# A change to a kernel

A Trainium2 kernel in raw Bass. Each change is traced through the code before it is run; then its result is given, and at the end why.

## The inputs

From the reference program:

~~~python
D_MODEL = 1024
BATCH = 1
SEQ = 256
DEPTH = 2
N_EVEN = (DEPTH + 1) // 2
N_ODD = DEPTH // 2
DN_ALPHA = (2.0 * DEPTH) ** 0.25
DN_BETA = (8.0 * DEPTH) ** -0.25
LN_EPS = 1e-5
NEG = -1e30
Q_BLOCK = 128
GM_WIDTH = D_MODEL // 2
GM_GROUPS = 4
GM_GROUP_DIM = GM_WIDTH // GM_GROUPS
GM_CHUNK = 128
MLA_HEADS = 8
MLA_NOPE = 64
MLA_ROPE = 32
MLA_V = 64
MLA_Q_RANK = D_MODEL // 4
MLA_KV_RANK = D_MODEL // 8
ROPE_BASE = 10000.0
AB_IN = 2 * GM_WIDTH + MLA_Q_RANK + MLA_KV_RANK + MLA_ROPE
AB_MIX = GM_WIDTH + MLA_HEADS * MLA_V
AB_SPLITS = (GM_WIDTH, 2 * GM_WIDTH, 2 * GM_WIDTH + MLA_Q_RANK,
             2 * GM_WIDTH + MLA_Q_RANK + MLA_KV_RANK)
NSA_HEADS = 16
NSA_GROUPS = 2
NSA_HPG = NSA_HEADS // NSA_GROUPS
NSA_DH = 64
NSA_CMP_LEN = 32
NSA_CMP_STRIDE = 16
NSA_CMP_HIDDEN = 256
NSA_SEL_LEN = 64
NSA_TOPK = 8
NSA_SEL_QBLOCK = 64
NSA_WINDOW = 512
NSA_BRANCHES = 3
NSA_KV = NSA_GROUPS * NSA_DH
C_MIX = NSA_HEADS * NSA_DH
NSA_FORCE = 1e4
MOE_GROUPS = 4
def setup_inputs(seed=0):
    out = dict(first_inputs(seed))
    for name, value in second_inputs(seed + 1).items():
        if name != "x":
            out[name + "_2"] = value
    return out
def setup_inputs(seed=0):
    import zlib
    import numpy as np
    out = dict(_drawn_inputs(seed))
    spreads = {}
    factors = {'ab_gm_ln_b': 7.038,
     'ab_mla_q_norm': 5.566,
     'ab_mla_kv_norm': 3.625,
     'c_cmp_pos': 3.972,
     'c_gate_b': 5.108,
     'moe_b_rg': 5.027,
     'moe_b_re': 5.488,
     'norm_mix_2': 7.652,
     'norm_ffn_2': 3.483,
     'attn_q_norm_2': 8.0,
     'attn_k_norm_2': 8.0,
     'moe_b_rg_2': 7.678,
     'moe_b_re_2': 6.547,
     'final_norm_2': 2.834}
    for name, (base, spread) in spreads.items():
        noise = np.random.default_rng([zlib.crc32(name.encode()), seed]).standard_normal(out[name].shape)
        drawn = base * np.exp(spread * noise) if base else spread * noise
        out[name] = __import__('jax').numpy.asarray(drawn.astype(out[name].dtype))
    for name, factor in factors.items():
        out[name] = (out[name] * factor).astype(out[name].dtype)
    return out
~~~

## The kernel

This version passes the check below. Parts that the changes do not touch are left out, as marked.

~~~python
from contextlib import ExitStack
import numpy as np
import concourse.bass as bass
from concourse import mybir
F32 = mybir.dt.float32
I32 = mybir.dt.int32
ALU = mybir.AluOpType
ACT = mybir.ActivationFunctionType
AX = mybir.AxisListType
P = 128
D = 1024
TOK = 256
TT = TOK // P
KC = D // P
# ... lines 15 to 30 left out
LN_EPS, RMS_EPS = 1e-5, 1e-6
CONSTS = 9
class Phase:
    def __init__(self, kind, layer, fn=0):
        self.kind, self.layer, self.fn = kind, layer, fn
        self.slot0 = 0
        self.moe = 0
        self.xt = 0
        self.h = 0
        self.ln = 0
        self.rms = 0
    def slots(self):
        if self.kind == "moe":
            return ROUNDS * moe_slots(self.fn)
        return {"ab": 6, "nsa": 20, "mod": 0, "gqa": 18, "fourier": 2}[self.kind]
def moe_slots(fn):
    return (2 * D * fn * SIDE + fn * D * SIDE) // (P * SLOT)
def build_model(nc, a, out, plan):
    with ExitStack() as ctx:
        def sb(name, shape, dt=F32):
            return ctx.enter_context(nc.sbuf_tensor(name, shape, dt))
        def sem(name):
            return ctx.enter_context(nc.semaphore(name))
        ring = sb("ring", [P, RING, SLOT])
        X = sb("X", [P, TT, D])
        XT = sb("XT", [P, KC, TOK])
        HM = sb("HM", [P, TT, D])
        gain = sb("gain", [P, D])
        shift = sb("shift", [P, D])
        mod = sb("mod", [P, 6 * D])
        mod_rows = sb("mod_rows", [P, 512])
        select = sb("select", [P, 16])
        work = sb("work", [P, 11300])
# ... lines 64 to 68 left out
        before = sb("before", [P, P])
# ... lines 70 to 73 left out
        stat = sb("stat", [P, 64])
        half = sb("half", [P, 64])
        extra_f = sb("extra_f", [P, 4])
        extra_i = sb("extra_i", [1, 4, 2], I32)
        acc = ctx.enter_context(nc.psum_tensor("acc", [P, TT, D], F32))
# ... lines 79 to 94 left out
        ln_used = sem("ln_used")
        var_ready = sem("var_ready")
        rstd_ready = sem("rstd_ready")
        mix_done = sem("mix_done")
        small = sem("small_loaded")
# ... lines 100 to 120 left out
        def bc(v, shape):
            return v.to_broadcast(shape)
# ... lines 123 to 136 left out
        def source(ph):
            return X if ph.kind in ("ab", "nsa") or (ph.kind == "moe" and ph.fn == FN1) else HM
        def by_chunk(v):
            return v[:, :, :].rearrange("p a (k c) -> p (a k) c", c=P)
        def input_wait(eng, ph, t=TT - 1):
# ... lines 142 to 146 left out
        def transpose_tensor(pe, src, ph=None):
# ... lines 148 to 154 left out
        def transpose_scalar(act, n, dst):
            act.wait_ge(xt_ps, 2 * n + 1)
            nc.scalar.copy(dst[:, :, 0:P], by_chunk(pa)).then_inc(xt_ready, 1)
# ... lines 158 to 160 left out
        def gain_pool(pool, n, g, b=None):
            if n:
                pool.wait_ge(ln_used, n)
            if b is None:
                pool.dma_start(gain[:, :], g.partition_broadcast(P)).then_inc(ln_loaded, 32)
                return
            pool.dma_start(gain[:, :], g.partition_broadcast(P)).then_inc(ln_loaded, 16)
            pool.dma_start(shift[:, :], b.partition_broadcast(P)).then_inc(ln_loaded, 16)
        class Tally:
            def __init__(self):
                self.n = 0
            def next(self):
                self.n += 1
                return self.n
        served, awaited, squares = Tally(), Tally(), Tally()
        def pow_pool(pool, cols, eps=None):
            n = served.next()
            pool.wait_ge(var_ready, n)
            x = stat[:, cols]
            if eps is not None:
                nc.gpsimd.tensor_scalar(x, x, eps, None, ALU.add).then_inc(eps_added, 1)
                pool.wait_ge(eps_added, n)
            else:
                pool.sem_inc(eps_added, 1)
            nc.gpsimd.tensor_tensor(x, x, half[:, 0:cols.stop - cols.start], ALU.pow).then_inc(rstd_ready, 1)
# ... lines 186 to 195 stand in the diff
            for t in range(TT):
                if mixed:
                    dve.wait_ge(mix_done, TT * ph.mix + t + 1)
                x = X[:, t, :]
                st, mv = stat[:, 12 * t:12 * t + 12], stat[:, 24 + 2 * t:26 + 2 * t]
# ... lines 201 to 205 left out
                v.tensor_scalar(stat[:, 32 + t:33 + t], mv[:, 1:2], LN_EPS, None, ALU.add).then_inc(var_ready, 1)
                link(v.scalar_tensor_tensor(x, x, mv[:, 0:1], gain[:, :], ALU.subtract, ALU.mult))
                rstd_wait(dve)
                v.scalar_tensor_tensor(x, x, stat[:, 32 + t:33 + t], shift[:, :], ALU.mult, ALU.add).then_inc(h_ready, 1)
                dve.wait_ge(h_ready, TT * ph.lnh + t + 1)
            dve.sem_inc(ln_used, 1)
# ... lines 212 to 221 stand in the diff
                square_scalar(act, X[:, t, :], 32 + t, to)
        def scale_vector(dve, ln, link, which):
            dve.wait_ge(ln_loaded, 32 * (ln + 1))
            link(nc.vector.scalar_tensor_tensor(shift[:, :], mod_of(which + 1), 1.0, gain[:, :], ALU.add, ALU.mult))
        def modulate_vector(dve, link, which, t, h):
            v = nc.vector
            link(v.tensor_tensor(HM[:, t, :], X[:, t, :], shift[:, :], ALU.mult))
            rstd_wait(dve)
            v.scalar_tensor_tensor(HM[:, t, :], HM[:, t, :], stat[:, 32 + t:33 + t], mod_of(which), ALU.mult, ALU.add).then_inc(h_ready, 1)
            dve.wait_ge(h_ready, h)
        def gated_vector(dve, link, which, t, n):
            link(nc.vector.tensor_tensor(HM[:, t, :], acc[:, t, :], mod_of(which)[:, :], ALU.mult))
            nc.vector.tensor_tensor(X[:, t, :], X[:, t, :], HM[:, t, :], ALU.add).then_inc(x_ready, 1)
            dve.wait_ge(x_ready, n)
        def mixed_vector(dve, ph, link):
            nxt = plan[ph.i + 1]
            dve.wait_ge(row_copied, ph.rows0)
            scale_vector(dve, nxt.ln, link, 3)
# ... lines 240 to 243 left out
            dve.sem_inc(ln_used, 1)
        area = Area(work)
# ... lines 246 to 257 left out
        m_t = [area.take(TT, NE) for _ in range(4)]
        m_g = [area.take(TT, NG) for _ in range(3)]
# ... lines 260 to 273 left out
        def router_pool(pool, ph):
# ... lines 275 to 277 left out
            for lo, hi, n in ((0, NG, "g"), (NG, NG + NE, "e")):
                pool.dma_start(wr[:, :, lo:hi], a[f"moe_w_r{n}{s}"][ph.layer].rearrange("(k p) n -> p k n", p=P)).then_inc(wr_loaded, 16)
                pool.dma_start(br[:, lo:hi], a[f"moe_b_r{n}{s}"][ph.layer].partition_broadcast(P)).then_inc(wr_loaded, 16)
# ... lines 281 to 304 left out
        def router_vector(dve, ph, link):
            v = nc.vector
            def first_of(out_, x, m, iv, tmp, n):
                link(v.tensor_tensor(tmp, x, bc(m.unsqueeze(2), [P, TT, n]), ALU.is_equal))
                link(v.scalar_tensor_tensor(tmp, tmp, -64.0, bc(iv.unsqueeze(1), [P, TT, n]), ALU.mult, ALU.add))
                link(v.tensor_reduce(m_s[:, 15, :], tmp, AX.X, ALU.min))
                link(v.tensor_tensor(out_, tmp, bc(m_s[:, 15, :].unsqueeze(2), [P, TT, n]), ALU.is_equal))
            dve.wait_ge(logits_done, ph.moe + 1)
            link(v.tensor_tensor(m_log, pa[:, :, 0:NG + NE], bc(br[:, :].unsqueeze(1), [P, TT, NG + NE]), ALU.add))
# ... lines 314 to 319 left out
            v.tensor_tensor(m_g[1], lg, bc(gmax.unsqueeze(2), [P, TT, NG]), ALU.subtract).then_inc(rexp_in, 1)
            link(v.tensor_scalar(m_g[2], m_g[0], 1.0, -NEG, ALU.subtract, ALU.mult))
            lm, o1, o2, tmp = m_t
            link(v.tensor_tensor(lm.rearrange("p t (g e) -> p t g e", g=NG), le.rearrange("p t (g e) -> p t g e", g=NG),
                                 bc(m_g[2].unsqueeze(3), [P, TT, NG, EPG]), ALU.add))
# ... lines 325 to 337 left out
            link(v.tensor_tensor(o1, o1, bc(w1.unsqueeze(2), [P, TT, NE]), ALU.mult))
            link(v.tensor_tensor(o2, o2, bc(w2.unsqueeze(2), [P, TT, NE]), ALU.mult))
# ... lines 340 to 349 left out
            dve.sem_inc(extra_ready, 1)
# ... lines 351 to 421 left out
        def round_scalar(act, ph, r, t, freed_up, freed_all):
            fn = ph.fn
            act.wait_ge(r["gathered"], t + 1 + START)
            nc.scalar.copy(m_xg[:, 0:4, :], pa[:, 0, :].rearrange("p (k c) -> p k c", c=P)).then_inc(r["xg_copied"], 1)
# ... lines 426 to 428 left out
            nc.scalar.copy(m_yg[:, 0:4, :], pa[:, 0, :].rearrange("p (k c) -> p k c", c=P)).then_inc(r["y_copied"], 1)
        def round_vector(dve, ph, r, t, g, freed_all):
# ... lines 431 to 438 left out
            v.tensor_tensor(one, bc(iota[:, :].unsqueeze(1).unsqueeze(1), shape),
                            bc(m_rank[:, :, ex].unsqueeze(3), shape), ALU.is_equal).then_inc(r["p_ready"], 1)
            dve.wait_ge(r["p_ready"], t + 1 + START)
            dve.wait_ge(r["pwt_ps"], t + START)
            v.tensor_tensor(gated, one, bc(m_w[:, :, ex].unsqueeze(3), shape), ALU.mult).then_inc(r["pw_ready"], 1)
# ... lines 444 to 494 left out
        def moe_other(eng, ph, body, last=False):
# ... lines 496 to 518 left out
        def tables_pool(pool, link):
# ... lines 520 to 522 left out
            g.memset(half[:, :], -0.5).then_inc(consts, 1)
# ... lines 524 to 538 left out
        MODC = 6 * D // 512
        CTXC = 2 * D // 512
        area = Area(work)
        area.at = 8208
        d_cond = area.take(KC, CAP)
        d_raw = area.take(2 * KC)
        d_sel = work[:, 6144:6144 + (MODC + CTXC) * P].rearrange("p (n c) -> p n c", c=P)
        c_mod = work[:, 9200:9200 + 2 * D]
        d_bank = acc[:, 0, 512:D]
        cond_ready, cond_silu = sem("cond_ready"), sem("cond_silu")
        part_copied, row_ps, row_copied, sel_ready = sem("part_copied"), sem("row_ps"), sem("row_copied"), sem("selectors_ready")
        work_free = sem("work_free")
        bias_loaded = sem("bias_loaded")
        rows_moved = [sem(f"rows_moved{i}") for i in range(2)]
        def rows_count(layer, n):
            done = 0
            for l in range(layer + 1):
                for m in range(n % 2, MODC if l < layer else n + 1, 2):
                    done += 32 if l == 0 and m < CTXC else 16
            return done
        def d_part(n, early):
            return work[:, 5120 + n % 2 * 512:5632 + n % 2 * 512] if n >= early else XT[:, 2 * (n % 2):2 * (n % 2) + 2, :].rearrange("p k c -> p (k c)")
        def w_mod_sync(sp, ph, layer):
            w = a["w_mod_2"][layer]
            for n in range(MODC):
                q = ph.slot_mod + n
# ... lines 565 to 576 stand in the diff
            if n == 0:
                pe.wait_ge(cond_silu, layer + 1)
            else:
                pe.wait_ge(part_copied, MODC * layer + n)
# ... lines 581 to 588 left out
        def block_scalar(act, ph, layer, n, early):
# ... lines 590 to 592 left out
            nc.scalar.copy(d_part(n, early), d_bank).then_inc(part_copied, 1)
        def rows_pool(pool, layer, early):
            if layer:
                pool.wait_ge(row_ps, MODC + CTXC)
            pool.dma_start(mod_rows[64:64 + MODC, :], a["b_mod_2"][layer].rearrange("(n c) -> n c", c=512)).then_inc(bias_loaded, 16)
            for n in range(MODC):
                pool.wait_ge(part_copied, MODC * layer + n + 1)
                part = d_part(n, early)
                pool.dma_start(mod_rows[4 * n:4 * n + 4, :], part[0:P:CAP, :]).then_inc(rows_moved[n % 2], 16)
                if layer == 0 and n < CTXC:
                    pool.dma_start(mod_rows[48 + 4 * n:52 + 4 * n, :], part[1:P:CAP, :]).then_inc(rows_moved[n % 2], 16)
        N_SHIFT_SCALE = 4
        def mod_blocks(ph):
# ... lines 606 to 615 stand in the diff
                pe.wait_ge(rows_moved[n % 2], rows_count(ph.layer, n))
            blocks = mod_blocks(ph)
            for i, n in enumerate(blocks):
                if i == 0 or i == N_SHIFT_SCALE:
                    pe.wait_ge(sel_ready, 2 * ph.layer + 1 + (i > 0))
                if i >= 4:
                    pe.wait_ge(row_copied, ph.rows0 + i - 3)
                nc.tensor.matmul(mod_bank(i), d_sel[:, n, :], mod_rows[:, :], start=True, stop=True).then_inc(row_ps, 1)
# ... lines 624 to 629 stand in the diff
                act.wait_ge(row_ps, ph.rows0 + i + 1)
# ... lines 631 to 639 stand in the diff
            return w[i * kk * P:(i + 1) * kk * P, cols].rearrange("(k p) c -> p k c", p=P)
        def stream_sync(sp, w, q0, n, kk, width):
            for i in range(n):
                dst = ring[:, (q0 + i) % RING, 0:kk * width].rearrange("p (k c) -> p k c", k=kk)
                src = weights_of(w, slice(0, width), kk, i)
                h = kk // 2
                slot_fill(sp, q0 + i, [(dst[:, 0:h, :], src[:, 0:h, :]), (dst[:, h:kk, :], src[:, h:kk, :])])
        area = Area(work)
# ... lines 648 to 656 left out
        CAUSAL = dict(e=t_e, rows=[(0, 0, P), (512, 2, TOK)], blocks=[(0, 0), (P, 512), (2 * P, P), (3 * P, 512 + TOK), (512, 512 + P), (512 + P, 512 + TOK + P)])
        WHOLE = dict(e=HM, rows=[(0, 0, 512)], blocks=[(b * P, b * P) for b in range(8)])
        def pair_rows(v, lo, w):
            return v[:, lo:lo + 2 * w].rearrange("p (u w) -> p u w", u=2)
# ... lines 661 to 688 left out
        def att_scalar(act, ph, sp):
            n0, n = ph.att0, ph.natt
            w = len(sp["blocks"]) * P
            for i in range(n + 3):
                if i < n:
# ... lines 694 to 697 left out
                    for lo, k, width in sp["rows"]:
                        for u in range(2):
                            c = slice(lo + u * width, lo + (u + 1) * width)
# ... lines 701 to 704 left out
                if 0 <= j < n:
# ... lines 706 to 708 left out
                    nc.scalar.copy(sp["pt"][:, j % 2, 0:w], acc[:, 1, 0:w]).then_inc(s_ptc, 1)
                j = i - 3
                if j >= 0 and j % sp["per_pair"] == sp["per_pair"] - 1:
                    act.wait_ge(s_pv, n0 + j + 1)
                    nc.scalar.copy(sp["out"][:, j // sp["per_pair"], :], acc[:, 0, 0:TOK]).then_inc(s_out, 1)
                if sp["extra"]:
                    sp["extra"](act, i)
        def att_vector(dve, ph, sp):
            n0, n = ph.att0, ph.natt
            v = nc.vector
            for i in range(n + 1):
                if i < n:
                    dve.wait_ge(s_done, n0 + i + 1)
                    flat = s_banks(i)[:, :, :].rearrange("p a c -> p (a c)")
                    if sp["masked"]:
                        for lo, k, width in sp["rows"]:
                            x = pair_rows(flat, lo, width)[:, :, width - P:width]
                            last = v.tensor_tensor(x, x, bc(causal[:, :].unsqueeze(1), [P, 2, P]), ALU.add)
# ... lines 727 to 730 left out
                    for lo, k, width in sp["rows"]:
                        last = v.tensor_reduce(t_m[:, i % 2, k:k + 2], pair_rows(flat, lo, width), AX.X, ALU.max, negate=True)
                    last.then_inc(s_max, 1)
                j = i - 1
                if j >= 0:
# ... lines 736 to 743 left out
                    for lo, k, width in sp["rows"]:
                        x = pair_rows(sp["e"][:, j % 2, :], lo, width)
                        last = v.tensor_tensor(x, x, bc(t_s[:, j % 2, k:k + 2].unsqueeze(2), [P, 2, width]), ALU.mult)
                    last.then_inc(s_norm, 1)
        def out_tensor(pe, ph, q0):
# ... lines 749 to 763 left out
            pe.sem_inc(mix_done, 1)
        NH, HD, NKV = 16, 64, 4
        NKEY = 2 * TOK
        area = Area(work)
        g_cx = area.take(TT, D)
        g_k = work[:, 0:2048].rearrange("p (t j u e) -> p t j u e", t=4, j=NKV, u=2)
# ... lines 770 to 772 left out
        g_tmp = area.take(D)
        area.at = 8800
        g_rope_flat = area.take(TT, 64)
        g_rope = g_rope_flat.rearrange("p t (s a e) -> p t s a e", s=2, a=2)
# ... lines 777 to 782 stand in the diff
        def gqa_spec(extra=None):
            def scores(i, banks):
                pair, t = i // TT, i % TT
                for u, keys in enumerate((g_kte, g_kto)):
# ... lines 787 to 793 left out
                               weights[:, (4 * u + b) * P:(4 * u + b + 1) * P], b == 0, b == 3)
            return dict(WHOLE, scores=scores, values=values, masked=False, gate=None, per_pair=TT, extra=extra, out=XT,
                        pt=work[:, 0:2048].rearrange("p (a c) -> p a c", a=2))
        def gqa_sync(sp, ph):
# ... lines 798 to 812 stand in the diff
            nc.gpsimd.memset(g_kte[HD:P, :, :], 0.0).then_inc(kt_cleared, 1)
            pool.wait_ge(kt_cleared, 1)
            nc.gpsimd.memset(g_kto[0:HD, :, :], 0.0).then_inc(kt_cleared, 1)
            pool.wait_ge(kt_cleared, 2)
            pow_pool(pool, slice(0, 48))
            rows_pool(pool, 1, G_EARLY)
        def gqa_tensor(pe, ph):
# ... lines 820 to 822 left out
            transpose_tensor(pe, g_cx)
            pe.wait_ge(xt_ready, 2 * (ph.xt + 2))
            for k in range(KC):
# ... lines 826 to 829 left out
                for t in range(TT):
                    fl = dict(start=(k == 0), stop=(k == KC - 1))
# ... lines 832 to 834 left out
                    nc.tensor.matmul(pa[:, t, :], lat, w[:, D:D + 512], **fl)
                    last = nc.tensor.matmul(pb[:, t, :], g_hct[:, k, t * P:(t + 1) * P], w[:, D:D + 512], **fl)
# ... lines 837 to 841 left out
            pe.wait_ge(part_copied, MODC + G_EARLY)
# ... lines 843 to 847 left out
            for j in range(NKV):
                for t in range(4):
                    last = nc.tensor.transpose((pa, pb)[j // 2][:, j % 2, t * P:(t + 1) * P],
                                               work[:, (t * NKV + j) * P:(t * NKV + j + 1) * P], ident[:, :])
# ... lines 852 to 854 left out
            att_tensor(pe, ph, gqa_spec(lambda e, i: G_EARLY <= i + G_EARLY - 3 < MODC and block_tensor(e, ph, 1, i + G_EARLY - 3)))
            out_tensor(pe, ph, ph.slot_mod + MODC)
        def gqa_scalar(act, ph):
# ... lines 858 to 861 left out
            for t in range(TT):
                last = nc.scalar.copy(HM[:, t, :], acc[:, t, :])
# ... lines 864 to 869 left out
            nc.scalar.mul(g_q[:, 0:4, :], acc[:, 0, :].rearrange("p (k c) -> p k c", c=TOK), HD ** -0.5)
            nc.scalar.copy(g_kte[0:HD, 0:2, :], pa[0:HD, :, :])
            nc.scalar.copy(g_kto[HD:P, 0:2, :], pa[HD:P, :, :]).then_inc(qkt_copied, 1)
            att_scalar(act, ph, gqa_spec(lambda e, i: G_EARLY <= i + G_EARLY - 3 < MODC and block_scalar(e, ph, 1, i + G_EARLY - 3, G_EARLY)))
# ... lines 874 to 886 stand in the diff
            dve.sem_inc(cx_ready, 1)
            transpose_vector(dve, ph.xt, XT)
            transpose_vector(dve, ph.xt + 1, g_hct)
            dve.wait_ge(freed, ph.slot0 + 4)
# ... lines 891 to 894 left out
            keys = work[:, 0:2048].rearrange("p (n u e) -> p n u e", u=2, e=HD)[:, :, 0, :]
            rows = [HM[:, 0, :].rearrange("p (h e) -> p h e", e=HD), HM[:, 1, :].rearrange("p (h e) -> p h e", e=HD), keys]
            sq = g_tmp.rearrange("p (h e) -> p h e", e=HD)
            for i, x in enumerate(rows):
                link(v.tensor_tensor(sq, x, x, ALU.mult))
                link(v.tensor_reduce(stat[:, 16 * i:16 * i + 16], sq, AX.X, ALU.add))
            link(v.tensor_scalar(stat[:, 0:48], stat[:, 0:48], 1.0 / HD, RMS_EPS, ALU.mult, ALU.add))
            dve.sem_inc(var_ready, 1)
            rstd_wait(dve)
            for i, x in enumerate(rows):
                link(v.tensor_tensor(x, x, bc(stat[:, 16 * i:16 * i + 16].unsqueeze(2), [P, 16, HD]), ALU.mult))
                link(v.tensor_tensor(x, x, bc(g_gain[:, i // 2, :].unsqueeze(1), [P, 16, HD]), ALU.mult))
            for t in range(TT):
                for x in (rows[t], keys[:, t * NKV:(t + 1) * NKV, :]):
# ... lines 909 to 911 left out
                    cos, sin = (bc(g_rope[:, t, s, :, :].unsqueeze(1), [P, n, 2, 16]) for s in range(2))
                    u1, u2 = (g_tmp[:, o:o + 32 * n].rearrange("p (h a e) -> p h a e", h=n, a=2) for o in (0, 512))
# ... lines 914 to 919 left out
            link(v.tensor_copy(work[:, 0:2048].rearrange("p (n u e) -> p n u e", u=2, e=HD)[:, :, 1, :], keys))
            dve.sem_inc(qk_ready, 1)
# ... lines 922 to 926 left out
            mixed_vector(dve, ph, link)
        GD = D // 4
        area = Area(work)
# ... lines 930 to 945 stand in the diff
                for t in range(TT):
                    last = nc.tensor.matmul((pa, pb)[c // 2 % 2][:, c % 2, :], HM[:, t, c * P:(c + 1) * P], f_tab[:, t, 0:2, :],
                                            start=(t == 0), stop=(t == 1))
# ... lines 949 to 958 left out
        def fourier_scalar(act, ph):
            act.wait_ge(f_done, 1)
            nc.scalar.copy(XT[:, 0:4, :], acc[:, 0, :].rearrange("p (k c) -> p k c", c=TOK)).then_inc(s_out, 1)
# ... lines 962 to 971 stand in the diff
            dve.wait_ge(f_done, 1)
            v.tensor_copy(XT[:, 4:8, :], acc[:, 1, :].rearrange("p (k c) -> p k c", c=TOK)).then_inc(s_out, 1)
            mixed_vector(dve, ph, link)
        NM, NOPE, ROPE, MV = 8, 64, 32, 64
        HQ = NOPE + ROPE
        GW = D // 2
        NGM = GW // P
        QR, KVR = D // 4, D // 8
        LAT = QR + KVR + ROPE
        AB_IN = 2 * GW + LAT
        wide = Area(mod)
# ... lines 983 to 987 left out
        area = Area(work)
# ... lines 989 to 1009 left out
        area = Area(work)
# ... lines 1011 to 1025 left out
        def ab_spec():
# ... lines 1027 to 1037 left out
            return dict(CAUSAL, scores=scores, values=values, masked=True, gate=None, per_pair=1, extra=None, out=XT[:, NGM:KC, :],
                        pt=work[:, 4096:6144].rearrange("p (a c) -> p a c", a=2))
        def ab_sync(sp, ph):
            stream_sync(sp, a["ab_w_in"][0], ph.slot0, 4, 2, AB_IN)
            stream_sync(sp, a["ab_w_o"][0], ph.slot0 + 4, 2, 4, D)
        def ab_pool(pool, ph):
# ... lines 1044 to 1048 left out
            pow_pool(pool, slice(0, 6))
            pool.wait_ge(vn_ready, 1)
            gain_pool(pool, ph.ln, a["ln1_g"][0], a["ln1_b"][0])
            tile_pows(pool, None)
        def ab_tensor(pe, ph):
            transpose_tensor(pe, X, ph)
            pe.wait_ge(xt_ready, 2 * (ph.xt + 1))
            for k in range(KC):
# ... lines 1057 to 1060 left out
                fl = dict(start=(k == 0), stop=(k == KC - 1), skip_group_check=True)
# ... lines 1062 to 1111 left out
        def ab_scalar(act, ph):
# ... lines 1113 to 1120 left out
            act.dma_start(gain[:, 0:GW], a["ab_gm_ln_g"][0].partition_broadcast(P)).then_inc(b_small, 16)
            act.dma_start(gain[:, GW:D], a["ab_gm_ln_b"][0].partition_broadcast(P)).then_inc(b_small, 16)
# ... lines 1123 to 1131 left out
            nc.scalar.copy(b_latt, pb[:, :, :].rearrange("p a (m c) -> p (a m) c", m=2)[:, 0:3, :]).then_inc(latt_copied, 1)
# ... lines 1133 to 1136 left out
            nc.scalar.copy(b_vals, pa[:, :, :]).then_inc(up_copied, 1)
# ... lines 1138 to 1142 left out
        def ab_vector(dve, ph, link):
# ... lines 1144 to 1158 left out
            dve.sem_inc(ang_ready, 1)
            link(v.tensor_tensor(b_mask, before[:, :], ident[:, :], ALU.add))
            dve.wait_ge(ws_ps, 1)
            link(v.tensor_tensor(b_wst, pb[:, 1, :].rearrange("p (g t) -> p g t", g=NGM), bc(b_mask.unsqueeze(1), [P, NGM, P]), ALU.mult))
            dve.sem_inc(ws_ready, 1)
# ... lines 1164 to 1167 left out
            junk = b_rot
            for t in range(TT):
                for lo, n, col in ((0, QR, 2), (QR, KVR, 4)):
                    x = b_lat[:, t, lo:lo + n]
                    link(v.tensor_tensor_reduce(out=junk[:, t, 0:n], in0=x, in1=x, scale=1.0 / n, scalar=0.0,
                                                op0=ALU.mult, op1=ALU.add, accum_out=stat[:, col + t:col + t + 1]))
            dve.wait_ge(gelu_ready, 1)
            for t in range(TT):
                last = v.bn_stats(stat[:, 8 + 6 * t:14 + 6 * t], b_v[:, t, :])
            link(last)
            for t in range(TT):
                last = v.bn_aggr(stat[:, 24 + 2 * t:26 + 2 * t], stat[:, 8 + 6 * t:14 + 6 * t])
            link(last)
            mv = stat[:, 24:28].rearrange("p (t s) -> p t s", s=2)
            link(v.tensor_copy(stat[:, 0:2], mv[:, :, 1]))
            v.tensor_scalar(stat[:, 0:6], stat[:, 0:6], LN_EPS, None, ALU.add).then_inc(var_ready, 1)
            rstd_wait(dve)
            for t in range(TT):
                for lo, n, col in ((0, QR, 2), (QR, KVR, 4)):
                    x = b_lat[:, t, lo:lo + n]
                    link(v.scalar_tensor_tensor(x, x, stat[:, col + t:col + t + 1], b_qg if lo == 0 else b_kvg, ALU.mult, ALU.mult))
            dve.sem_inc(lat_ready, 1)
            for t in range(TT):
                last = v.tensor_scalar(b_v[:, t, :], b_v[:, t, :], mv[:, t, 0:1], stat[:, t:t + 1], ALU.subtract, ALU.mult)
            link(last)
            link(v.tensor_tensor(b_v, b_v, bc(gain[:, 0:GW].unsqueeze(1), [P, TT, GW]), ALU.mult))
            link(v.tensor_tensor(b_v, b_v, bc(gain[:, GW:D].unsqueeze(1), [P, TT, GW]), ALU.add))
            dve.sem_inc(vn_ready, 1)
# ... lines 1196 to 1209 left out
            link(v.tensor_tensor(y.rearrange("p g (n t) -> p g n t", n=TT), pa[:, :, :].rearrange("p a (m n t) -> p (a m) n t", m=2, n=TT),
                                 bc(b_bs.unsqueeze(2), [P, NGM, TT, P]), ALU.add))
            dve.sem_inc(gm_read, 1)
            link(v.tensor_tensor(y, y, b_u, ALU.mult))
            dve.sem_inc(s_out, 1)
# ... lines 1215 to 1217 left out
            link(v.tensor_copy(b_k[:, :, :, NOPE:HQ], bc(b_kr.unsqueeze(2), [P, TT, NM, ROPE])))
# ... lines 1219 to 1221 left out
            cs = [bc(z.unsqueeze(2), [P, TT, NM, R2]) for z in (b_cos, b_sin)]
            rotate(x1, x2, x1, x2, *cs, *u)
            dve.sem_inc(b_qk, 1)
# ... lines 1225 to 1238 left out
        wide = Area(mod)
# ... lines 1240 to 1243 left out
        area = Area(work)
# ... lines 1245 to 1267 left out
        def nsa_spec(extra=None):
# ... lines 1269 to 1285 left out
            return dict(CAUSAL, scores=scores, values=values, masked=True, per_pair=2, extra=extra, out=XT,
                        pt=work[:, 9200:11248].rearrange("p (a c) -> p a c", a=2),
                        gate=lambda i: n_gate[:, :, (i % 2 + 1) * SH + i // 2 * 2:(i % 2 + 1) * SH + i // 2 * 2 + 2])
        def nsa_sync(sp, ph):
# ... lines 1290 to 1293 left out
            stream_sync(sp, a["c_w_o"][0], ph.slot_mod + MODC, 2, 4, D)
        def nsa_pool(pool, ph):
            pool.wait_ge(phase_done, ph.i)
            for dst, src in ((n_w2[:, 0, :, :], a["c_w_ck2"][0].rearrange("(c p) n -> p c n", p=P)),
# ... lines 1298 to 1304 stand in the diff
            for m, fill in ((n_open, 0.0), (n_shut, NEG)):
                nc.gpsimd.affine_select(out=m, in_=m, compare_op=ALU.is_ge, fill=fill, base=-(CL - 1),
                                        pattern=[[P, TT], [-CS, NB]], channel_multiplier=1).then_inc(n_opened, 1)
            for i, z in enumerate((n_vc, n_kt[SD:P, 0, :, :, :], n_kt[0:SD, 1, :, :, :], n_pct)):
                nc.gpsimd.memset(z, 0.0).then_inc(n_cleared, 1)
                pool.wait_ge(n_cleared, i + 1)
            gain_pool(pool, ph.ln, a["ln1_g"][ph.layer], a["ln1_b"][ph.layer])
            rows_pool(pool, 0, N_EARLY)
            tile_pows(pool, None)
        def nsa_tensor(pe, ph):
# ... lines 1315 to 1318 left out
            for k in range(KC):
# ... lines 1320 to 1322 left out
                end = dict(stop=(k == KC - 1), skip_group_check=True)
# ... lines 1324 to 1360 left out
            pe.wait_ge(small, ph.small)
# ... lines 1362 to 1371 left out
            for t in range(TT):
                for h in range(SH):
                    r = slice(64 * (h % 2), 64 * (h % 2) + 64)
# ... lines 1375 to 1390 left out
            att_tensor(pe, ph, nsa_spec(lambda e, i: N_EARLY <= i + N_EARLY - 3 < MODC and block_tensor(e, ph, 0, i + N_EARLY - 3)))
            out_tensor(pe, ph, ph.slot_mod + MODC)
        def nsa_scalar(act, ph):
            transpose_scalar(act, ph.xt, XT)
            act.wait_ge(n_first, 1)
# ... lines 1396 to 1401 stand in the diff
            act.wait_ge(freed, ph.slot0 + 6)
            nc.scalar.activation(n_hid[0:SG * NB, :, :], pb[0:SG * NB, :, 0:HID], ACT.Gelu_apprx_tanh).then_inc(n_hcp, 1)
            act.wait_ge(n_xin, 1)
            nc.scalar.activation(n_e, n_e, ACT.Exp).then_inc(n_xout, 1)
# ... lines 1406 to 1410 left out
            for t in range(TT):
                act.wait_ge(n_tps, t + 1)
                nc.scalar.copy(n_pct[0:NB, 0:8, t * P:(t + 1) * P], acc[0:NB, 0, :].rearrange("p (h c) -> p h c", c=P)).then_inc(n_tcp, 1)
            att_scalar(act, ph, nsa_spec(lambda e, i: N_EARLY <= i + N_EARLY - 3 < MODC and block_scalar(e, ph, 0, i + N_EARLY - 3, N_EARLY)))
        def nsa_vector(dve, ph, link):
# ... lines 1416 to 1419 left out
            for u in range(2):
                r = slice(u * SD, (u + 1) * SD)
                last = v.tensor_copy(n_kt[r, u, :, :, :], pa[r, :, :].rearrange("p i (g c) -> p i g c", g=SG))
            last.then_inc(n_second, 1)
            dve.wait_ge(small, ph.small)
            for i in range(2):
                for g in range(SG):
                    seen = pb[:, i, g * TOK:(g + 1) * TOK]
                    src = bass.AP(seen.tensor, seen.offset, [list(seen.ap[0]), [2, CC], [CS, NB]])
                    last = v.tensor_tensor(n_ft[:, i, :, g * NB:(g + 1) * NB], src, bc(n_pos[:, i * CC:(i + 1) * CC].unsqueeze(2), [P, CC, NB]), ALU.add)
# ... lines 1430 to 1435 left out
            v.tensor_tensor(n_gate, n_v[:, :, 3 * P:VW], bc(n_gb.unsqueeze(1), [P, TT, 3 * SH]), ALU.add).then_inc(n_gin, 1)
# ... lines 1437 to 1444 left out
            for t in range(TT):
                for u in range(2):
                    half_n = SH // 2 * NB
                    last = v.scalar_tensor_tensor(n_e[:, t, u::2, :], pa[:, u, t * half_n:(t + 1) * half_n].rearrange("p (h n) -> p h n", n=NB),
                                                  1.0, bc(n_shut[:, t, :].unsqueeze(1), [P, SH // 2, NB]), ALU.mult, ALU.add)
            link(last)
            link(v.tensor_reduce(n_max, n_e, AX.X, ALU.max))
            v.tensor_tensor(n_e, n_e, bc(n_max.unsqueeze(3), [P, TT, SH, NB]), ALU.subtract).then_inc(n_xin, 1)
# ... lines 1453 to 1457 left out
            link(v.tensor_tensor(n_e, n_e, bc(n_sum.unsqueeze(3), [P, TT, SH, NB]), ALU.mult))
            link(v.tensor_tensor(n_e, n_e, bc(n_open.unsqueeze(2), [P, TT, SH, NB]), ALU.mult))
            dve.sem_inc(n_pr, 1)
# ... lines 1461 to 1466 left out
        last_ph = plan[-1]
        final = last_ph.kind not in ("ab", "nsa") and last_ph.fn != FN1
        @block.sync
        def _(sp):
            if plan[0].kind == "moe":
                for s in full:
                    sp.sem_inc(s, FILL)
            sp.dma_start(X[:, :, :], a["x"].rearrange("(t p) d -> p t d", p=P)).then_inc(x_loaded, 16)
            sp.dma_start(select[:, :], a["mod_select"]).then_inc(select_loaded, 16)
            for ph in plan:
                if ph.kind != "mod":
                    dict(ab=ab_sync, nsa=nsa_sync, gqa=gqa_sync, fourier=fourier_sync, moe=moe_sync)[ph.kind](sp, ph)
            sp.wait_ge(phase_done, len(plan) + final)
# ... lines 1480 to 1482 left out
        def _(pool):
            tables_pool(pool, Link(pool, poo))
            for ph in plan:
                if ph.kind == "moe":
                    router_pool(pool, ph)
                    if ph.fn == FN1:
                        gain_pool(pool, ph.ln, a["ln2_g"][ph.layer], a["ln2_b"][ph.layer])
# ... lines 1490 to 1497 stand in the diff
        @block.tensor
        def _(pe):
            if plan[0].kind == "moe":
                pe.sem_inc(freed, RING)
            pe.sem_inc(xfreed, CREDIT)
            for r in R:
                for s in r.values():
                    pe.sem_inc(s, START)
            for ph in plan:
                if ph.kind == "moe":
                    transpose_tensor(pe, source(ph), ph)
                    moe_tensor(pe, ph)
                else:
                    dict(ab=ab_tensor, nsa=nsa_tensor, mod=mod_tensor, gqa=gqa_tensor, fourier=fourier_tensor)[ph.kind](pe, ph)
        @block.scalar
        def _(act):
            for ph in plan:
                if ph.kind == "moe":
# ... lines 1516 to 1520 left out
                else:
                    dict(ab=ab_scalar, nsa=nsa_scalar, mod=mod_scalar, gqa=gqa_scalar, fourier=fourier_scalar)[ph.kind](act, ph)
# ... lines 1523 to 1525 left out
        def _(dve):
# ... lines 1527 to 1530 left out
            for ph in plan:
                if ph.kind == "moe":
# ... lines 1533 to 1535 left out
                    if ph.i + 1 < len(plan) and plan[ph.i + 1].kind == "mod":
                        dve.sem_inc(work_free, 1)
# ... lines 1538 to 1542 left out
                elif ph.kind != "mod":
                    dict(ab=ab_vector, nsa=nsa_vector, gqa=gqa_vector, fourier=fourier_vector)[ph.kind](dve, ph, link)
                dve.sem_inc(phase_done, 1)
                if ph.i + 1 < len(plan) and ph.fn == FN1 and plan[ph.i + 1].kind == "mod":
                    dve.sem_inc(x_ready, TT)
            if final:
                dve.wait_ge(ln_loaded, 32 * (last_ph.ln + 2))
                for t in range(TT):
                    rstd_wait(dve)
                    link(nc.vector.scalar_tensor_tensor(X[:, t, :], X[:, t, :], stat[:, 32 + t:33 + t], gain[:, :], ALU.mult, ALU.mult))
                dve.sem_inc(phase_done, 1)
def make_plan(kinds):
    plan = []
    slot = RING if kinds[0][0] == "moe" else 0
    moe = xt = h = ln = small = att = out_ = masked = rows = mix = x = 0
    for i, (kind, layer, fn) in enumerate(kinds):
        ph = Phase(kind, layer, fn)
        ph.i = i
        block1 = kind in ("ab", "nsa") or fn == FN1
        if not block1 and kind != "mod":
            h += 1
        ph.slot0, ph.moe, ph.xt, ph.h, ph.ln, ph.att0, ph.out0, ph.masked0 = slot, moe, xt, h, ln, att, out_, masked
        ph.natt = {"ab": 4, "nsa": 16, "gqa": 16}.get(kind, 0)
        ph.slot_mod = slot + {"nsa": 6, "gqa": 4}.get(kind, 0)
# ... lines 1567 to 1573 stand in the diff
        xt += {"mod": 0, "fourier": 0, "gqa": 2}.get(kind, 1)
# ... lines 1575 to 1581 stand in the diff
        mix += kind in ("ab", "nsa", "gqa", "fourier")
        if block1:
            x = TT
        ph.x0 = x
        x += 0 if block1 or kind == "mod" else TT
        plan.append(ph)
    return plan
# ... lines 1589 to 1609 left out
KINDS = [("ab", 0, 0), ("moe", 0, FN1), ("nsa", 1, 0), ("moe", 1, FN1),
         ("mod", 0, 0), ("gqa", 0, 0), ("moe", 0, FN2), ("mod", 1, 0), ("fourier", 1, 0), ("moe", 1, FN2)]
AS_THEY_ARE = """ab_w_in ab_gm_ln_g ab_gm_ln_b ab_gm_ws ab_gm_bs ab_mla_q_norm ab_mla_kv_norm ab_mla_w_uq ab_mla_w_uk
ab_mla_w_uv ab_w_o c_w_in c_w_ck1 c_w_ck2 c_w_cv1 c_w_cv2 c_gate_b c_w_o moe_w_rg moe_b_rg moe_w_re moe_b_re
moe_w_gate moe_w_up moe_w_down ln1_g ln1_b ln2_g ln2_b ctx_2 w_mod_2 b_mod_2 norm_mix_2 norm_ffn_2 attn_w_qkv_2
attn_q_norm_2 attn_k_norm_2 attn_w_o_2 fourier_w_o_2 moe_w_rg_2 moe_b_rg_2 moe_w_re_2 moe_b_re_2 moe_w1_2 moe_w3_2
moe_w2_2 final_norm_2""".split()
def kernel(**inputs):
# ... lines 1618 to 1621 left out
    given["x"] = np.ascontiguousarray(inputs["x"]).reshape(TOK, D)
    given["pos_cols"] = np.ascontiguousarray(np.asarray(inputs["positions"]).reshape(TT, P).T)
    given["cond"] = by_feature(np.asarray(inputs["c_2"]), np.asarray(inputs["c_ctx_2"]))
# ... lines 1625 to 1627 left out
    given["rope_axes"] = axis_tables()
    given["dft"] = dft_tables()
    a = {n: nc.dram_tensor(f"in_{n}", v.shape, mybir.dt.from_np(v.dtype), kind="ExternalInput").ap() for n, v in given.items()}
    out = nc.dram_tensor("out", (TOK, D), F32, kind="ExternalOutput").ap()
    build_model(nc, a, out, make_plan(KINDS))
    r = run_bass_kernel_spmd(nc, [{f"in_{n}": v for n, v in given.items()}], core_ids=[0])
    return r.results[0]["out"].reshape(1, TOK, D)
~~~

## The check

Each version is built for the chip and then run in the instruction-level simulator with its race detector on. The run must end, and the outputs must be finite and agree with the reference within bounds. A version can fail by a data race, a semaphore race, a deadlock, NaN or inf, wrong values, a read of memory that it has not written, or a refusal by the build. The simulator fills memory that was never written with NaN and refuses most reads of bytes that still belong to an earlier tile.

## Change 1, to the kernel above

~~~diff
--- before.py
+++ after.py
@@ -186,10 +186,8 @@
         def tile_pows(pool, eps):
             for t in range(TT):
                 pow_pool(pool, slice(32 + t, 33 + t), eps)
-        def rstd_wait(dve, ahead=0):
-            for _ in range(ahead + 1):
-                n = awaited.next()
-            dve.wait_ge(rstd_ready, n)
+        def rstd_wait(dve):
+            dve.wait_ge(rstd_ready, awaited.next())
         def ln_vector(dve, ph, link, mixed=False):
             dve.wait_ge(ln_loaded, 32 * (ph.ln + 1))
             v = nc.vector
@@ -212,10 +210,10 @@
         junk = work[:, 9200:9200 + D]
         def mod_of(i):
             return mod[:, i * D:(i + 1) * D]
-        def square_scalar(act, x, col, to=junk):
+        def square_scalar(act, x, col, to=junk, ready=var_ready):
             nc.scalar.activation(to, x, ACT.Square, scale=float(D) ** -0.5, accum_out=stat[:, col:col + 1]).then_inc(squared, 1)
             act.wait_ge(squared, squares.next())
-            act.sem_inc(var_ready, 1)
+            act.sem_inc(ready, 1)
         def squares_scalar(act, first, to=junk):
             for t in range(TT):
                 act.wait_ge(x_ready, first + t + 1)
@@ -565,12 +563,9 @@
                 dst = ring[:, q % RING, :].rearrange("p (k c) -> p k c", k=KC)
                 src = w[:, n * 512:(n + 1) * 512].rearrange("(k p) c -> p k c", p=P)
                 slot_fill(sp, q, [(dst[:, 0:4, :], src[:, 0:4, :]), (dst[:, 4:8, :], src[:, 4:8, :])])
-        def cond_pool(pool, layer):
-            pool.dma_start(d_raw, a["cond"]).then_inc(small, 16)
         def cond_vector(dve, layer):
             nc.vector.memset(d_cond, 0.0).then_inc(cond_ready, 1)
         def cond_scalar(act, ph, layer):
-            act.wait_ge(small, ph.small)
             act.wait_ge(cond_ready, layer + 1)
             nc.scalar.activation(d_cond[:, :, 0:2], d_raw.rearrange("p (c k) -> p k c", c=2), ACT.Silu).then_inc(cond_silu, 1)
         def block_tensor(pe, ph, layer, n):
@@ -606,10 +601,6 @@
             return [*range(N_SHIFT_SCALE), *(range(MODC, MODC + CTXC) if ph.layer == 0 else ()), *range(N_SHIFT_SCALE, MODC)]
         def mod_bank(i):
             return (pa, pb)[i // 2 % 2][:, i % 2, :]
-        def mod_pool(pool, ph):
-            pool.wait_ge(work_free, ph.layer + 1)
-            for lo, hi in ((0, N_SHIFT_SCALE), (N_SHIFT_SCALE, MODC + CTXC)):
-                nc.gpsimd.tensor_copy(d_sel[:, lo:hi, :], bc(select[:, lo:hi].unsqueeze(2), [P, hi - lo, P])).then_inc(sel_ready, 1)
         def mod_tensor(pe, ph):
             pe.wait_ge(bias_loaded, 16 * (ph.layer + 1))
             for n in (MODC - 2, MODC - 1):
@@ -624,6 +615,10 @@
             pe.wait_ge(row_copied, ph.rows0 + len(blocks))
         flat_xt = XT[:, 0:4, :].rearrange("p k c -> p (k c)")
         def mod_scalar(act, ph):
+            act.wait_ge(work_free, ph.layer + 1)
+            for lo, hi in ((0, N_SHIFT_SCALE), (N_SHIFT_SCALE, MODC + CTXC)):
+                nc.scalar.copy(d_sel[:, lo:hi, :], bc(select[:, lo:hi].unsqueeze(2), [P, hi - lo, P])).then_inc(sel_ready, 1)
+            (gqa_loads, fourier_loads)[ph.layer](act)
             for i, n in enumerate(mod_blocks(ph)):
                 if ph.layer == 1 and i == N_SHIFT_SCALE:
                     squares_scalar(act, ph.x0 - TT, flat_xt)
@@ -631,9 +626,9 @@
                 dst = mod[:, n * 512:(n + 1) * 512] if n < MODC else c_mod[:, (n - MODC) * 512:(n - MODC + 1) * 512]
                 nc.scalar.copy(dst, mod_bank(i)).then_inc(row_copied, 1)
                 if ph.layer == 0 and n == MODC + CTXC - 1:
-                    act.wait_ge(small, plan[ph.i + 1].small)
+                    act.wait_ge(g_small, 16 * G_SMALL)
                     for t in range(TT):
-                        square_scalar(act, g_cx[:, t, :], 34 + t, flat_xt)
+                        square_scalar(act, g_cx[:, t, :], 34 + t, flat_xt, cx_var)
             if ph.layer == 0:
                 squares_scalar(act, ph.x0 - TT, flat_xt)
         def weights_of(w, cols, kk, i):
@@ -777,6 +772,7 @@
         g_gain = area.take(2, HD)
         g_kte = work[:, 9200:11248].rearrange("p (j t) -> p j t", j=NKV)
         g_kto = work[:, 6144:8192].rearrange("p (j t) -> p j t", j=NKV)
+        cx_var, cx_rstd = sem("context_squares"), sem("context_rstd")
         cx_ready, kt_cleared, q_copied = sem("context_ready"), sem("keys_cleared"), sem("q_copied")
         qk_ready, qkt_ps, qkt_copied = sem("qk_ready"), sem("qkt_ps"), sem("qkt_copied")
         G_EARLY = 8
@@ -798,15 +794,20 @@
             stream_sync(sp, a["attn_w_qkv_2"][0], ph.slot0, 4, 2, D + 2 * NKV * HD)
             w_mod_sync(sp, ph, 1)
             stream_sync(sp, a["attn_w_o_2"][0], ph.slot_mod + MODC, 2, 4, D)
+        g_small, G_SMALL = sem("gqa_small_loaded"), 6
+        def gqa_loads(act):
+            act.dma_start(g_cx, a["ctx_2"][0].rearrange("(t p) d -> p t d", p=P)).then_inc(g_small, 16)
+            act.dma_start(g_tmp, a["norm_mix_2"][0].partition_broadcast(P)).then_inc(g_small, 16)
+            act.dma_start(g_rope_flat, a["rope_axes"].rearrange("(t p) e -> p t e", p=P)).then_inc(g_small, 16)
+            act.dma_start(g_gain[:, 0, :], a["attn_q_norm_2"][0].partition_broadcast(P)).then_inc(g_small, 16)
+            act.dma_start(g_gain[:, 1, :], a["attn_k_norm_2"][0].partition_broadcast(P)).then_inc(g_small, 16)
+            act.dma_start(d_raw, a["cond"]).then_inc(g_small, 16)
         def gqa_pool(pool, ph):
-            pool.dma_start(g_cx, a["ctx_2"][0].rearrange("(t p) d -> p t d", p=P)).then_inc(small, 16)
-            pool.dma_start(g_rope_flat, a["rope_axes"].rearrange("(t p) e -> p t e", p=P)).then_inc(small, 16)
-            pool.dma_start(g_gain[:, 0, :], a["attn_q_norm_2"][0].partition_broadcast(P)).then_inc(small, 16)
-            pool.dma_start(g_gain[:, 1, :], a["attn_k_norm_2"][0].partition_broadcast(P)).then_inc(small, 16)
-            cond_pool(pool, 1)
-            pool.dma_start(g_tmp, a["norm_mix_2"][ph.layer].partition_broadcast(P)).then_inc(small, 16)
-            for t in range(TT):
-                pow_pool(pool, slice(34 + t, 35 + t), RMS_EPS)
+            pool.wait_ge(cx_var, TT)
+            cx = stat[:, 34:34 + TT]
+            nc.gpsimd.tensor_scalar(cx, cx, RMS_EPS, None, ALU.add).then_inc(cx_rstd, 1)
+            pool.wait_ge(cx_rstd, 1)
+            nc.gpsimd.tensor_tensor(cx, cx, half[:, 0:TT], ALU.pow).then_inc(cx_rstd, 1)
             tile_pows(pool, RMS_EPS)
             pool.wait_ge(cx_ready, 1)
             pool.wait_ge(row_ps, ph.rows0)
@@ -874,13 +875,13 @@
         def gqa_vector(dve, ph, link):
             v = nc.vector
             cond_vector(dve, 1)
-            dve.wait_ge(small, ph.small)
+            dve.wait_ge(g_small, 16 * G_SMALL)
             dve.wait_ge(row_copied, ph.rows0 - MODC + N_SHIFT_SCALE)
             link(v.scalar_tensor_tensor(shift[:, :], mod_of(1), 1.0, g_tmp, ALU.add, ALU.mult))
             link(v.scalar_tensor_tensor(c_mod[:, D:], c_mod[:, D:], 1.0, g_tmp, ALU.add, ALU.mult))
-            rstd_wait(dve, 1)
             for t in range(TT):
                 modulate_vector(dve, link, 0, t, TT * (ph.h - 1) + t + 1)
+            dve.wait_ge(cx_rstd, 2)
             for t in range(TT):
                 link(v.tensor_tensor(g_cx[:, t, :], g_cx[:, t, :], c_mod[:, D:], ALU.mult))
                 link(v.scalar_tensor_tensor(g_cx[:, t, :], g_cx[:, t, :], stat[:, 34 + t:35 + t], c_mod[:, 0:D], ALU.mult, ALU.add))
@@ -930,16 +931,19 @@
         f_tab_flat = area.take(2, 4 * TOK)
         f_tab = f_tab_flat.rearrange("p t (s n) -> p t s n", s=4)
         f_a = area.take(KC, 2 * TOK)
+        f_gain = work[:, 9200:9200 + D]
+        f_small, F_SMALL = sem("fourier_small_loaded"), 2
         f_ps, f_copied, f_done = sem("dft_ps"), sem("dft_copied"), sem("dft_done")
         def fourier_sync(sp, ph):
             stream_sync(sp, a["fourier_w_o_2"][0], ph.slot0, 2, 4, D)
+        def fourier_loads(act):
+            act.dma_start(f_gain, a["norm_mix_2"][1].partition_broadcast(P)).then_inc(f_small, 16)
+            act.dma_start(f_tab_flat, a["dft"].rearrange("(t p) n -> p t n", p=P)).then_inc(f_small, 16)
         def fourier_pool(pool, ph):
-            pool.dma_start(f_tab_flat, a["dft"].rearrange("(t p) n -> p t n", p=P)).then_inc(small, 16)
-            gain_pool(pool, ph.ln, a["norm_mix_2"][ph.layer])
             tile_pows(pool, RMS_EPS)
         def fourier_tensor(pe, ph):
             input_wait(pe, ph)
-            pe.wait_ge(small, ph.small)
+            pe.wait_ge(f_small, 16 * F_SMALL)
             for c in range(KC):
                 if c >= 4:
                     pe.wait_ge(f_copied, c - 3)
@@ -962,10 +966,10 @@
         def fourier_vector(dve, ph, link):
             v = nc.vector
             dve.wait_ge(row_copied, ph.rows0 - MODC + N_SHIFT_SCALE)
-            scale_vector(dve, ph.ln, link, 0)
+            dve.wait_ge(f_small, 16 * F_SMALL)
+            link(v.scalar_tensor_tensor(shift[:, :], mod_of(1), 1.0, f_gain, ALU.add, ALU.mult))
             for t in range(TT):
                 modulate_vector(dve, link, 0, t, TT * (ph.h - 1) + t + 1)
-            dve.sem_inc(ln_used, 1)
             for c in range(KC):
                 dve.wait_ge(f_ps, c + 1)
                 v.tensor_copy(f_a[:, c, :], (pa, pb)[c // 2 % 2][:, c % 2, :]).then_inc(f_copied, 1)
@@ -1298,7 +1302,7 @@
                              (n_w2[:, 1, :, :], a["c_w_cv2"][0].rearrange("(c p) n -> p c n", p=P)),
                              (n_pos, a["cmp_pos_cols"]), (n_gb, a["c_gate_b"][0].partition_broadcast(P))):
                 pool.dma_start(dst, src).then_inc(small, 16)
-            cond_pool(pool, 0)
+            pool.dma_start(d_raw, a["cond"]).then_inc(small, 16)
             nc.gpsimd.memset(n_open, 1.0).then_inc(n_opened, 1)
             nc.gpsimd.memset(n_shut, 0.0).then_inc(n_opened, 1)
             pool.wait_ge(n_opened, 2)
@@ -1396,6 +1400,7 @@
             for i in range(TT):
                 last = nc.scalar.mul(n_qt[:, 4 * i:4 * i + 4, :], acc[:, i, :].rearrange("p (k c) -> p k c", c=TOK), SD ** -0.5)
             last.then_inc(n_ccp, 1)
+            act.wait_ge(small, ph.small)
             cond_scalar(act, ph, 0)
             act.wait_ge(n_gin, 1)
             nc.scalar.activation(n_gate, n_gate, ACT.Sigmoid).then_inc(n_gout, 1)
@@ -1490,8 +1495,8 @@
                     else:
                         gain_pool(pool, ph.ln, a["norm_ffn_2"][ph.layer])
                     tile_pows(pool, None if ph.fn == FN1 else RMS_EPS)
-                else:
-                    dict(ab=ab_pool, nsa=nsa_pool, mod=mod_pool, gqa=gqa_pool, fourier=fourier_pool)[ph.kind](pool, ph)
+                elif ph.kind != "mod":
+                    dict(ab=ab_pool, nsa=nsa_pool, gqa=gqa_pool, fourier=fourier_pool)[ph.kind](pool, ph)
             if final:
                 gain_pool(pool, last_ph.ln + 1, a["final_norm_2"])
                 tile_pows(pool, RMS_EPS)
@@ -1567,7 +1572,7 @@
         ph.rows0 = rows
         rows += {0: 16, 1: 12}[layer] if kind == "mod" else 0
         ph.nout = {"ab": 5, "nsa": 8, "gqa": 8, "fourier": 2}.get(kind, 0)
-        small += 16 * {"ab": 0, "nsa": 5, "moe": 0, "gqa": 6, "fourier": 1, "mod": 0}[kind]
+        small += 16 * {"ab": 0, "nsa": 5, "moe": 0, "gqa": 0, "fourier": 0, "mod": 0}[kind]
         ph.small = small
         slot += ph.slots()
         moe += kind == "moe"
@@ -1575,7 +1580,7 @@
         att += ph.natt
         out_ += ph.nout
         masked += ph.natt if kind in ("ab", "nsa") else 0
-        ln += kind not in ("mod", "gqa")
+        ln += kind not in ("mod", "gqa", "fourier")
         ph.lnh = h
         h += block1
         ph.mix = mix
~~~

### Trace

1. Hunks in order.
- `rstd_wait` loses `ahead`.
- `square_scalar` gains `ready=var_ready`.
- `cond_pool` goes, and `cond_scalar` loses its `small` wait.
- `mod_pool` goes. Its `work_free` wait and two `d_sel` copies move to ScalarE in `mod_scalar`, followed by `gqa_loads` or `fourier_loads`.
- Context squares signal `cx_var`.
- New semaphores: `cx_var`, `cx_rstd`, `g_small`, `f_small`.
- `gqa_pool` loses six DMAs and handles `stat[:, 34:36]` in one pair of instructions.
- `gqa_vector` waits `g_small` and `cx_rstd`.
- Fourier gets `f_gain = work[:, 9200:10224]` and drops its `gain_pool`, `scale_vector` and one `ln_used` increment.
- NSA loads `d_raw` inline and waits `small` on ScalarE.
- Plan counts for `small` and `ln` change.

2. `rstd_ready` counts. In gqa, Pool formerly served 2 context columns, 2 tiles and 1 of 48 columns; VectorE awaited 2+1+1+1. Now Pool serves 2+1. VectorE awaits one in each `modulate_vector` and one for the 48 columns, so 3. ScalarE increments `var_ready` twice through `squares_scalar` and VectorE once. Both sides match. No other printed caller uses `ahead`.

3. Could the new `cx_var` let two writers meet one threshold? In mod 0, ScalarE can square the context while VectorE is still in the FN1 layer norm, incrementing `var_ready`. The context goes to `cx_var`, which only ScalarE increments and only `pool.wait_ge(cx_var, TT)` awaits. ScalarE's later `var_ready` increments follow `act.wait_ge(x_ready, ...)`, and `dve.sem_inc(x_ready, TT)` comes after the norm and `phase_done`. The increments on `var_ready` therefore stay ordered.

4. `cx_rstd`: Pool's add gives 1, Pool waits 1, the pow gives 2, VectorE waits 2. Accumulator writes to columns 34 and 35 precede `cx_var` because `square_scalar` waits `squared` first. The norm touches `24:28` and 32, 33 in stat, not 34 or 35. `half[:, 0:TT]` is two columns against `stat[:, 34:36]`; shapes agree. VectorE overwrites `g_cx` only after `cx_rstd` 2, hence after both squares read it.

5. `small` count. NSA issues two `n_w2`, `n_pos`, `n_gb` and `d_raw`: five, 80. The plan adds 16*5, and ScalarE waits 80 before `cond_scalar(act, ph, 0)`. For layer 1, ScalarE already waited `g_small` 96 in mod 0. `gqa_loads` has six DMAs, matching `G_SMALL = 6`; Fourier has two, matching `F_SMALL = 2`. All waits ask for the full total, so partial DMA completions cannot satisfy them.

6. `ln` counts. Values: ab 0, moe 1, nsa 2, moe 3, gqa 4 without a step, moe 4, fourier 5 without a step, moe 5. Final `gain_pool` uses 6. `ln_used` increments: four block-1 phases, then one `mixed_vector` each in gqa and fourier, total 6. Final wait 6 is reachable. Loads: indices 0 to 6, seven; the final VectorE wait is 32*(5+2) = 224 = 7*32. The moe load with n=5 waits for gqa's `mixed_vector`, which had finished reading `gain`. Fourier no longer reads the old gain, so the early load harms nothing.

7. `select` on ScalarE: who orders its load? The `select_loaded` wait is in lines left out. The passing version read `select` on Pool. If Pool's tables waited, Pool's later `rstd_ready` reaches VectorE, which then raises `work_free`, which ScalarE awaits. That chain carries the order across. The broadcast step-0 read and fp32 SBUF output are ordinary ScalarE operands.

8. `d_sel` spans 6144 + 16*128 = 8192. `sel_ready` gets 1 and 2 in layer 0, 3 and 4 in layer 1; PE waits `2*layer+1+(i>0)`, giving 1, 2, 3, 4. In gqa, Pool's `g_kto` memset on the same bytes waits `row_ps` at 16, after every selector matmul, which followed the ScalarE writes.

9. Question: Pool formerly reached `mod_pool` only after its moe norm pows. Is `work_free` alone sufficient now? In mod 0 the old order also had Pool past both LN tiles. In mod 1, however, Pool's last pows were for the norm at the moe's start, before its rounds, so `work_free` was what protected the old `d_sel` and `f_tab_flat` writes from round accesses by ScalarE, VectorE and PE. The same VectorE line raises it for both moe kinds. The round bodies are left out in part, but this use supports the guard. After `work_free` the printed LN code touches X, stat, gain and shift, none in `work`.

10. Pool's own accesses to `work` are not ordered by its queue against these writes. Its moe router loads feed PE and VectorE before rounds; some of the lines are left out. Its row DMAs from `d_part` are covered by `rows_moved` waits before mod blocks, and ended before the moe.

11. Earlier matmuls into pa and pb: mod 1 had `work_free` through `sel_ready` already. ScalarE writes to `mod` in layer 1: the first four blocks fill 0:2048, `mod_of(0)` and `(1)`. Before the fifth, `squares_scalar` waits on X from the moe, so the gate `mod_of(5)` is read first. In layer 0, writes to `flat_xt` follow `row_ps`, hence `rows_moved`, so part DMAs out of XT have landed.

12. `f_gain` at 9200:10224: `f_tab` 0:2048, `f_a` 2048:6144, `d_sel` 6144:8192 are disjoint. `c_mod` is written only in layer 0. `junk` shares the bytes, but ScalarE waits `squared` after each use, and mod 1 squares into `flat_xt`. The next moe's squares need X after fourier's mix, after `f_gain` was read. gqa's `g_kte` readers ended before moe 0. The DMA follows `work_free`.

13. gqa loads: `d_raw` 8464:8480 if CAP is 32, rope 8800:8928, gains 8928:9056, `g_cx` 0:2048; `g_tmp` has its old place. `d_cond` is below `d_raw`, so VectorE's memset does not meet the DMA. ScalarE may issue DMAs, as in `ab_scalar`.

14. Deadlock check: ScalarE waits `work_free` (VectorE, before LN), then `row_ps` (PE, after `sel_ready`), then `g_small`. Pool waits `cx_var`, which needs no Pool work in that phase. Fourier's pows wait on ScalarE squares, which wait for VectorE's X. No cycle appears.

15. Weighing: every printed count balances and no fault was found. The riskiest access is ScalarE's `d_sel` write and loads right after moe, closed by `act.wait_ge(work_free, ph.layer + 1)`. The remaining doubt is Pool's unseen moe accesses. The forecast is a pass.

Verdict before the run: it passes the check (chance of passing: 83 in 100).

### Result

The version passed the check.

## Why change 1 passed

A near version failed with a semaphore race:

~~~text
SemaphoreRace: Activation (I-5318) increments semaphore 120:var_ready from 9 to 10 and is not ordered after Pool (I-1226)'s wait for it >= 8, which can be met by DVE (I-6724) (incremented it to 8) and also by this update: on hardware the wait may pass after either.
~~~

From that version to this one:

~~~diff
--- before.py
+++ after.py
@@ -187,8 +187,6 @@
             for t in range(TT):
                 pow_pool(pool, slice(32 + t, 33 + t), eps)
-        def rstd_wait(dve, ahead=0):
-            for _ in range(ahead + 1):
-                n = awaited.next()
-            dve.wait_ge(rstd_ready, n)
+        def rstd_wait(dve):
+            dve.wait_ge(rstd_ready, awaited.next())
         def ln_vector(dve, ph, link, mixed=False):
             dve.wait_ge(ln_loaded, 32 * (ph.ln + 1))
@@ -213,8 +211,8 @@
         def mod_of(i):
             return mod[:, i * D:(i + 1) * D]
-        def square_scalar(act, x, col, to=junk):
+        def square_scalar(act, x, col, to=junk, ready=var_ready):
             nc.scalar.activation(to, x, ACT.Square, scale=float(D) ** -0.5, accum_out=stat[:, col:col + 1]).then_inc(squared, 1)
             act.wait_ge(squared, squares.next())
-            act.sem_inc(var_ready, 1)
+            act.sem_inc(ready, 1)
         def squares_scalar(act, first, to=junk):
             for t in range(TT):
@@ -631,5 +629,5 @@
                     act.wait_ge(g_small, 16 * G_SMALL)
                     for t in range(TT):
-                        square_scalar(act, g_cx[:, t, :], 34 + t, flat_xt)
+                        square_scalar(act, g_cx[:, t, :], 34 + t, flat_xt, cx_var)
             if ph.layer == 0:
                 squares_scalar(act, ph.x0 - TT, flat_xt)
@@ -775,4 +773,5 @@
         g_kte = work[:, 9200:11248].rearrange("p (j t) -> p j t", j=NKV)
         g_kto = work[:, 6144:8192].rearrange("p (j t) -> p j t", j=NKV)
+        cx_var, cx_rstd = sem("context_squares"), sem("context_rstd")
         cx_ready, kt_cleared, q_copied = sem("context_ready"), sem("keys_cleared"), sem("q_copied")
         qk_ready, qkt_ps, qkt_copied = sem("qk_ready"), sem("qkt_ps"), sem("qkt_copied")
@@ -805,6 +804,9 @@
             act.dma_start(d_raw, a["cond"]).then_inc(g_small, 16)
         def gqa_pool(pool, ph):
-            for t in range(TT):
-                pow_pool(pool, slice(34 + t, 35 + t), RMS_EPS)
+            pool.wait_ge(cx_var, TT)
+            cx = stat[:, 34:34 + TT]
+            nc.gpsimd.tensor_scalar(cx, cx, RMS_EPS, None, ALU.add).then_inc(cx_rstd, 1)
+            pool.wait_ge(cx_rstd, 1)
+            nc.gpsimd.tensor_tensor(cx, cx, half[:, 0:TT], ALU.pow).then_inc(cx_rstd, 1)
             tile_pows(pool, RMS_EPS)
             pool.wait_ge(cx_ready, 1)
@@ -878,7 +880,7 @@
             link(v.scalar_tensor_tensor(shift[:, :], mod_of(1), 1.0, g_tmp, ALU.add, ALU.mult))
             link(v.scalar_tensor_tensor(c_mod[:, D:], c_mod[:, D:], 1.0, g_tmp, ALU.add, ALU.mult))
-            rstd_wait(dve, 1)
             for t in range(TT):
                 modulate_vector(dve, link, 0, t, TT * (ph.h - 1) + t + 1)
+            dve.wait_ge(cx_rstd, 2)
             for t in range(TT):
                 link(v.tensor_tensor(g_cx[:, t, :], g_cx[:, t, :], c_mod[:, D:], ALU.mult))
~~~

The place most easily broken is `var_ready`. `work_free` is raised at the end of a moe followed by a mod phase, separately from `phase_done`. Once the selector copies and the gqa loads run on ScalarE, no printed line orders its context squares after Pool's `tile_pows` for the layer-1 FN1 norm. In the passing kernel `mod_pool` sat behind those pows in Pool's program, and `sel_ready`, PE and `row_ps` carried that order to ScalarE.

Here `square_scalar(act, g_cx[:, t, :], 34 + t, flat_xt, cx_var)` keeps the early increments off `var_ready`. The only printed wait on `cx_var` is Pool's `pool.wait_ge(cx_var, TT)`, with ScalarE its only incrementer. ScalarE's later `var_ready` increments wait for `x_ready`, which `dve.sem_inc(x_ready, TT)` raises after the norm.

The near version sent the squares to `var_ready`. Serves count 3 (ab), 2, 2, 2, so `>= 8` is the first tile of that norm and 9 the second. The message's Activation increment, 9 to 10, is then likely the first context square, and DVE's increment to 8 the first tile's epsilon add. The deciding rule: an increment that a wait does not count, but by which the wait can also be met, must be ordered after the wait or after the increments that the wait counts, and the message's increment is ordered after neither. In that version Pool could take the power of an unwritten variance; no chip run shows this.

The trace in hindsight. The forecast was right. Step 3 decided it: it names the overlap of context squares with the norm and the `cx_var` split that closes it. Step 10's row DMAs "ended before the moe" is not shown: the printed waits on `rows_moved` stand in the mod phase, after that moe. Step 4's list for the norm leaves out `stat[:, 0:24]`, the `bn_stats` area; columns 34 and 35 stay untouched. Steps 7, 9 and 10 rest partly on left-out lines (`select_loaded`, the round bodies, the router), and step 13's addresses assume a CAP of 32 and an unseen place for `g_tmp`. The pass settles these doubts for the checker only. The counts of 5 and 3 serves, 80, 96, 224, 6 and 8192 recount correctly.

To carry over. When work moves from one engine to another, list the order the old queue gave for free, and check every shared semaphore that the freed engine can now increment while another engine's earlier wait on it is still open.
